# A change to a kernel

A Trainium2 kernel in raw Bass. Each change is traced through the code before it is run; then its result is given, and at the end why.

## The inputs

From the reference program:

~~~python
D_MODEL = 1024
BATCH = 1
SEQ = 512
DEPTH = 1
HEAD_DIM = 64
A_GROUPS = ((128, 1), (512, 4), (2048, 16))
A_HEADS = 4
B_Q_HEADS = 8
B_KV_HEADS = 2
B_GROUP = B_Q_HEADS // B_KV_HEADS
B_WINDOW = 128
C_HEADS = 4
X_HEADS = 4
MEM_LEN = 256
D_FF = -(-8 * D_MODEL // (3 * 256)) * 256
NUM_BUCKETS = 32
MAX_DISTANCE = 2048
BLOCK = 128
N_A_BIAS = len(A_GROUPS) * A_HEADS
N_BIAS_HEADS = N_A_BIAS + B_Q_HEADS
FGATE_BIAS = 3.0
NEG_INF = -1e30
LN_EPS = 1e-5
ALPHA = (2 * DEPTH) ** 0.25
BETA = (8 * DEPTH) ** -0.25
IN_SPLITS = (
    len(A_GROUPS) * A_HEADS * HEAD_DIM,
    len(A_GROUPS) * A_HEADS * HEAD_DIM,
    len(A_GROUPS) * A_HEADS * HEAD_DIM,
    B_Q_HEADS * HEAD_DIM,
    B_KV_HEADS * HEAD_DIM,
    B_KV_HEADS * HEAD_DIM,
    C_HEADS * HEAD_DIM,
    C_HEADS * HEAD_DIM,
    C_HEADS * HEAD_DIM,
    C_HEADS,
    3 * D_MODEL,
)
IN_WIDTH = sum(IN_SPLITS)
SPLIT_POINTS = [int(p) for p in np.cumsum(IN_SPLITS)[:-1]]
~~~

The reference program's inputs, by name, type and shape:

~~~text
x: float32 [1, 512, 1024]
mem: float32 [1, 256, 1024]
w_in: float32 [1, 1024, 6916]
b_in: float32 [1, 6916]
attn_sinks: float32 [1, 8]
w_branch_a: float32 [1, 256, 1024]
w_branch_b: float32 [1, 512, 1024]
w_branch_c: float32 [1, 256, 1024]
w_mix_out: float32 [1, 1024, 1024]
ln1_g: float32 [1, 1024]
ln1_b: float32 [1, 1024]
w_xq: float32 [1, 1024, 256]
w_xkv: float32 [1, 1024, 512]
w_xo: float32 [1, 256, 1024]
ln2_g: float32 [1, 1024]
ln2_b: float32 [1, 1024]
w_ffn_in: float32 [1, 1024, 5632]
w_ffn_out: float32 [1, 2816, 1024]
ln3_g: float32 [1, 1024]
ln3_b: float32 [1, 1024]
rel_bias: float32 [32, 20]
~~~

## The kernel

This version passes the check below. Parts that the changes do not touch are left out, as marked.

~~~python
from contextlib import ExitStack
import numpy as np
import concourse.bass as bass
from concourse import mybir
from concourse.alu_op_type import AluOpType as ALU
F32 = mybir.dt.float32
F32R = mybir.dt.float32r
BF16 = mybir.dt.bfloat16
ACT = mybir.ActivationFunctionType
P = 128
D = 1024
SEQ = 512
MEM = 256
DH = 64
KT = D // P
TT = SEQ // P
N_AH, N_G = 4, 3
N_BH, N_BKV, N_CH, N_XH = 8, 2, 4, 4
D_FF = 2816
# ... lines 20 to 29 left out
GATES = 3844
# ... lines 31 to 60 left out
T_QA, T_KA, T_KC, T_QB, T_N = 0, 6, 12, 16, 22
T_KB, T_QC, T_MASK, T_RECIP, T_WIDE = T_KA, T_KA + 2, T_KC + 2, T_QA + 2, T_QA + 4
# ... lines 63 to 67 left out
PVBC = 18
PQB = 22
PG = 31
PM = 63
# ... lines 72 to 74 left out
PXO = 77
PF = 79
PO = PF + 2 * (D_FF // P)
P_END = PO + D_FF // P
N_PAIR = D // 256
FF_T = D_FF // P
FF_PAIR = FF_T // 2
FRONT = ([("piece", 18), ("scores", 0), ("piece", 19), ("scores", 1), ("piece", 20), ("scores", 2), ("piece", 21),
          ("scores", 3), ("piece", 22), ("piece", 23), ("piece", 24), ("forward", 0), ("piece", 25), ("piece", 26),
# ... lines 84 to 94 stand in the diff
N_GROUP_PAIRS = 22
C_AT = [0, 128, 384, 768]
C_SCORES_AT = [10, 12, 14, 16]
# ... lines 98 to 108 left out
def make_jobs():
    jobs = []
    for h in range(N_AH):
        base, pair, part = 2048 * h, h - h % 2, h % 2
        even, odd = head_units(pair), head_units(pair + 1)
# ... lines 114 to 116 left out
        for at, kind, b0, first in ((1, "A1", 896, True), (3, "A2", 1408, False)):
# ... lines 118 to 131 left out
        pair, at = h - h % 2, [2048 * h + a for a in C_AT]
# ... lines 133 to 156 left out
    order, split = [], PVBC
# ... lines 158 to 167 left out
        first = 2 * j - 7 if j < 8 else C_SCORES_AT[j - 8]
# ... lines 169 to 171 left out
def build_layer(nc, A, out):
    JOBS = make_jobs() + make_cross_jobs()
# ... lines 174 to 196 left out
    for n, (j, g) in enumerate(group_list):
        kind, h, first, last = JOBS[j][1][g][2:]
        key = (j, "A12" if kind in ("A1", "A2") else kind, h)
# ... lines 200 to 222 left out
    w_f1 = A["w_ffn_in"][0].rearrange("(k p) n -> p k n", p=P)
# ... lines 224 to 227 left out
    with ExitStack() as ctx:
        def sem(name):
            return ctx.enter_context(nc.semaphore(name))
        def sb(name, shape, dt=F32, stack=None):
            return (stack or ctx).enter_context(nc.sbuf_tensor(name, shape, dt))
        sb("pad_base", [P, 96])
        raw = [sb(f"raw{i}", [P, 2048]) for i in range(2)]
        w_hi = [sb(f"w_hi{i}", [P, 1024], F32R) for i in range(2)]
        w_lo = [sb(f"w_lo{i}", [P, 1024], F32R) for i in range(2)]
# ... lines 237 to 242 stand in the diff
        sink = sb("sink", [P, N_BH])
        neg_sink = sb("neg_sink", [P, N_BH])
# ... lines 245 to 253 left out
        with ExitStack() as st:
# ... lines 255 to 266 left out
            cum3 = sb("cum3", [P, TT, 3, N_CH], F32, st)
            cparts = sb("cparts", [P, TT, N_CH, 3], BF16, st)
# ... lines 269 to 274 stand in the diff
        with ExitStack() as st:
            memt_hi = sb("memt_hi", [P, KT, MEM], F32R, st)
# ... lines 277 to 283 stand in the diff
            vbc = sb("vbc", [P, TT, VBC_N], F32, st)
            sb("pad_vbc", [P, LINE_PAD], F32, st)
# ... lines 286 to 291 left out
        with ExitStack() as st:
# ... lines 293 to 305 left out
            sb("hold_p", [P, 4 * 2048 - TT * D - 3 * SEG_N - P - N_BIAS - (SEG_N + 1) // 2 - 3 * N_BIAS - P // 2], F32, st)
# ... lines 307 to 309 left out
            moved = sb("moved", [P, TT * 2 * 24], F32, st)
            shift = sb("shift", [P, 896], BF16, st)
# ... lines 312 to 317 stand in the diff
                sg = sb("sg", [P, 6, 512], F32, st)
                mt = sb("mt", [P, 3, 512], F32, st)
            with ExitStack() as st:
# ... lines 321 to 323 left out
                with ExitStack() as st2:
# ... lines 325 to 338 left out
                xr = sb("xr", [P, SEQ], F32, st)
                xm = sb("xm", [P, SEQ], F32, st)
                sb("pad_c", [P, 2 * KT * SEQ + PAD_V - N_XH // 2 * MEM - 2 * N_XH * DH - 6 * 1024 - 3 * SEQ], F32, st)
                qx = sb("qx", [P, 2, SEQ], F32, st)
                probx = sb("probx", [P, 2, 2048], F32, st)
                ptx = sb("ptx", [P, PT_SLOTS, 512], F32, st)
                ox_hi = sb("ox_hi", [P, 2, SEQ], F32R, st)
# ... lines 346 to 352 stand in the diff
        first_hi, first_lo = sem("first_hi"), sem("first_lo")
        hi_done, lo_done, piece_done = sem("hi_done"), sem("lo_done"), sem("piece_done")
        x_in = {turn: sem(f"x_in{turn[0]}_{turn[1]}") for turn in X_TURNS}
        mem_in, small_in, resid_in = sem("mem_in"), sem("small_in"), sem("resid_in")
        table_src, one_hot_ready, rel_ready = sem("table_src"), sem("one_hot_ready"), sem("rel_ready")
        const_ready = sem("const_ready")
        turned, turn_hi, turn_lo = sem("turned"), sem("turn_hi"), sem("turn_lo")
        mem_turned, mem_hi, mem_lo = sem("mem_turned"), sem("mem_hi"), sem("mem_lo")
        seg_ps, seg_ready, seg_out, table_in = sem("seg_ps"), sem("seg_ready"), sem("seg_out"), sem("table_in")
# ... lines 362 to 373 left out
        abs_ready, act_f, lparts_ready, cum_ps, cum_ready, cumt_ps, cumt_out = (
            sem("abs_ready"), sem("act_f"), sem("lparts_ready"), sem("cum_ps"), sem("cum_ready"), sem("cumt_ps"), sem("cumt_out"))
        o_hi_done, o_lo_done = sem("o_hi_done"), sem("o_lo_done")
        o_ab_hi, o_ab_lo = sem("o_ab_hi"), sem("o_ab_lo")
        sig_done, merged_even, merged_odd = sem("sig_done"), sem("merged_even"), sem("merged_odd")
        merge_step, ffn_step = sem("merge_step"), sem("ffn_step")
        var_done = sem("var_done")
        half_norm = sem("half_norm")
        rows_done, y_done, mean_done, sq_done, rstd_done, norm_done, gb_in = (
            sem("rows_done"), sem("y_done"), sem("mean_done"), sem("sq_done"), sem("rstd_done"), sem("norm_done"), sem("gb_in"))
# ... lines 384 to 389 stand in the diff
                return 48 + h * TT + t
# ... lines 391 to 431 left out
        def split_slot(p):
            for first, n, hi, lo in ((PM + 2, 4, x_hi, x_lo), (PKX, 2, k_hi, k_lo), (PXQ, 2, c_hi, c_lo), (PXO + 1, 1, k_hi, k_lo)):
                if first <= p < first + n:
                    return hi[:, p - first, :], lo[:, p - first, :]
            if p == PXO:
# ... lines 437 to 446 stand in the diff
            if PM + 6 <= p < PM + 8:
                return p - 5
            if PKX <= p < PXQ:
                return PM
            if PXQ <= p < PVX or p == PXO:
                return PM + 8
            if PVX <= p < PXO:
                return p - 5
            if p == PXO + 1:
                return PKX + 1
            if PF <= p < PF + 2:
                return p - 3
            if PF + 2 <= p < PF + 4:
                return PXQ + 2
            if PO + FF_T - N_TAIL <= p < PO + FF_T - 2:
                return PO
            if PO + FF_T - 2 <= p:
                return p - 5
            return p - 1
        def raw_piece(p):
            hi, lo = split_slot(p)
            i, slot = piece_place(p)
# ... lines 469 to 482 left out
        def piece_place(p):
            c = chunk_of(p)
            first = 2 * c if p <= PQB + 4 else 2 * c - 1
# ... lines 486 to 488 left out
        def chunk_loads(c):
            r = raw[c % 2]
            k8 = r[:, :].rearrange("p (k c) -> p k c", k=KT)
# ... lines 492 to 497 left out
            if p < PVBC:
                n0 = 256 * (c - 3)
# ... lines 500 to 505 left out
            if c < 13:
                n0 = QB + 256 * (c - 11)
# ... lines 508 to 510 left out
            if c < 16:
                n0 = QC + 256 * (c - 14)
# ... lines 513 to 523 left out
        CG, CM, CF, CO = 16, 32, 40, 40 + 2 * FF_PAIR
        arrivals = [0, 0]
        arrive_at = {}
        for c in range(CO + FF_PAIR):
            n_dma = 6 // 2 if CG <= c < CM and (c - CG) % 4 == 3 else len(chunk_loads(c)) if c < CG or CM <= c < CF else 1
# ... lines 529 to 534 stand in the diff
            first_chunk = raw[0][:, :].rearrange("p (k c) -> p k c", k=KT)
            for n, (t, hf) in enumerate(X_TURNS):
                if t < 2:
                    cols = slice(512 * hf, 512 * hf + 512)
                    sp.dma_start(x_nat[:, t, cols], A["x"][0, t * P:(t + 1) * P, cols]).then_inc(x_in[t, hf], 16)
                elif hf == 0:
                    sp.dma_start(x_nat[:, t, :], A["x"][0, t * P:(t + 1) * P, :]).then_inc(x_in[t, hf], 16)
                if n == 0:
                    sp.dma_start(first_chunk[:, 0:4, :], chunk_loads(0)[0][1][:, 0:4, :]).then_inc(first_in, 16)
# ... lines 544 to 579 left out
            for i in range(N_PAIR):
                for q in range(4):
                    sp.wait_ge(lo_done, i * 8 + (PG + 2 * q - 2))
                    k8 = raw[q % 2][:, :].rearrange("p (k c) -> p k c", k=KT)
                    if q < 3:
                        n0 = GATES + q * D + i * 256
# ... lines 586 to 589 left out
            for c in range(CM, CF):
                load(c)
                if c == CM:
                    sp.wait_ge(o_ab_lo, N_OUT_AB)
                    sp.wait_ge(o_lo_done, KT - N_OUT_AB)
                    sp.dma_start(resid[:, :, :], A["x"][0].rearrange("(t p) n -> p t n", p=P)).then_inc(resid_in, 16)
                    for i, w in enumerate(("ln1_g", "ln1_b")):
                        sp.dma_start(gb[:, i, :], A[w][0:1, :].to_broadcast([P, D])).then_inc(gb_in, 16)
# ... lines 598 to 616 stand in the diff
            for c in range(2):
                sp.wait_ge(norm_done, 3 * TT + c)
                cols = slice(512 * c, 512 * c + 512)
                sp.dma_start(out[0, (TT - 1) * P:, cols], resid[:, TT - 1, cols]).then_inc(stored, 16)
            sp.wait_ge(stored, 16 * (TT + 1))
        @block.gpsimd
        def _(pool):
# ... lines 624 to 686 left out
            for m in range(N_OUT_AB):
# ... lines 688 to 693 left out
                pool.tensor_tensor(o_lo[:, m, :], qk[:, OUT_TILES[m], :], o_hi[:, m, :].bitcast(F32),
                                   ALU.subtract).then_inc(o_ab_lo, 1)
            def widen_cross(pair):
                c = stat_col("X", 2 * pair, 0)
                pool.wait_ge(rsum_ready, N_OUT - N_AH + pair + 1)
                if pair:
                    pool.wait_ge(recip_ps, N_OUT - N_AH + 1)
# ... lines 701 to 711 stand in the diff
        def _(act):
# ... lines 713 to 720 stand in the diff
                t, hf = n // 2, n % 2
                act.wait_ge(turned, count + 1)
                act.copy(xt_hi[:, 4 * hf:4 * hf + 4, t * P:(t + 1) * P],
                         ps[:, 2 * t + hf, :].rearrange("p (k c) -> p k c", k=4)).then_inc(turn_hi, 1)
            def first_split(q):
                act.wait_ge(first_in, 16)
                cols = slice(512 * q, 512 * q + 512)
                act.copy(w_hi[0][:, cols], raw[0][:, cols]).then_inc((first_hi, hi_done)[q], 1)
# ... lines 729 to 733 left out
            def exps(j, b):
                units = JOBS[j][0][b]
                first = bank_units_end[(j, b)] - len(units)
# ... lines 737 to 909 left out
            split(PF + 2)
            split(PF + 3)
            square(TT + 2)
# ... lines 913 to 942 stand in the diff
        @block.vector
        def _(dve):
# ... lines 945 to 948 left out
                dve.wait_ge(dve_step, chain[0])
# ... lines 950 to 956 stand in the diff
                t, hf = n // 2, n % 2
                dve.wait_ge(turn_hi, count + 1)
                at = (slice(None), slice(4 * hf, 4 * hf + 4), slice(t * P, (t + 1) * P))
                dve.tensor_tensor(xt_lo[at], ps[:, 2 * t + hf, :].rearrange("p (k c) -> p k c", k=4),
                                  f32(xt_hi[at]), ALU.subtract).then_inc(turn_lo, 1)
            def first_rest(q):
                dve.wait_ge((first_hi, hi_done)[q], 1)
# ... lines 964 to 1230 left out
            def gate_iteration(i, last):
                for q in range(8):
                    if 0 < q < 7:
                        gate_rest(i, q + 1, 0)
                    if q >= 6:
# ... lines 1236 to 1261 left out
                        dve.tensor_tensor(ml, mt[:, 0, :], f32(mh), ALU.subtract).then_inc(merge_step, 1)
            gate_iteration(0, False)
            with dve.Fori(1, N_PAIR - 1) as i:
                gate_iteration(i, False)
            gate_iteration(N_PAIR - 1, True)
            def norm_sums(n, halves=(0, 1)):
                t = n % TT
                if n == 0:
                    dve.wait_ge(resid_in, 16)
                for c in halves:
                    if (t, c) == (TT - 1, 1):
                        dve.wait_ge(piece_done, (PM + KT, PXO + 2, P_END)[n // TT])
                    else:
                        dve.wait_ge(rows_done, (2 * TT - 1) * (n // TT) + 2 * t + c + 1)
                    v = resid[:, t, c * 512:(c + 1) * 512]
                    dve.scalar_tensor_tensor(out=v, in0=v, scalar=ALPHA, in1=ps[:, 2 * t + c, :], op0=ALU.mult, op1=ALU.add,
                                             accum_out=row_sum[:, t, c:c + 1]).then_inc(y_done, 1)
# ... lines 1279 to 1281 left out
                dve.tensor_scalar(neg_mean[:, t:t + 1], row_sum[:, t, 0:1], row_sum[:, t, 1:2], -1.0 / D, ALU.add,
                                  ALU.mult).then_inc(mean_done, 1)
# ... lines 1284 to 1398 left out
            rest_of(PF + 3)
            norm_gamma(TT + 3)
# ... lines 1401 to 1439 stand in the diff
                if t < TT - 1:
                    norm_out(2 * TT + t)
# ... lines 1442 to 1445 left out
        def _(pe):
            def mm3(dst, a_hi, a_lo, b_hi, b_lo, start, stop):
                pe.matmul(dst, a_hi, b_hi, start=start, stop=False)
                pe.matmul(dst, a_lo, b_hi, start=False, stop=False)
                return pe.matmul(dst, a_hi, b_lo, start=False, stop=stop)
            def tile_piece(p, bank, a_hi=xt_hi, a_lo=xt_lo, cols=slice(0, SEQ), at=0, signal=True, ks=range(KT)):
                wh, wl = (w.rearrange("p (k c) -> p k c", k=KT) for w in split_slot(p))
# ... lines 1453 to 1463 left out
            def v_piece(p, k0, nk, cols, place, pick, x_hi=xt_hi, x_lo=xt_lo, tiles=TT):
                s = p % 2
                wh, wl = (w[s][:, 0:nk * cols].rearrange("p (k c) -> p k c", k=nk) for w in (w_hi, w_lo))
                for kk in range(nk):
                    k = k0 + kk
                    for t in range(tiles):
                        bank, c0, first, last = place(t)
# ... lines 1471 to 1725 left out
            def gate_iteration(i, first=False):
# ... lines 1727 to 1739 left out
                for b in range(2):
# ... lines 1741 to 1747 left out
                    wh, wl = (w[p % 2][:, :].rearrange("p (k c) -> p k c", k=KT) for w in (w_hi, w_lo))
# ... lines 1749 to 1755 left out
            def rows_part(p, k, t, n, a_hi, a_lo, start, stop):
                w_h, w_l = split_slot(p)
                cols = slice(n * 512, (n + 1) * 512)
                rows = slice(t * P, (t + 1) * P)
                return mm3(ps[:, 2 * t + n, :], a_hi[:, k, rows], a_lo[:, k, rows], w_h[:, cols], w_l[:, cols], start, stop)
            def rows_tail(p0, n_k, n_tail, t, a_hi, a_lo, ready=None, halves=(0, 1), part=slice(0, None)):
# ... lines 1762 to 1768 stand in the diff
                            ins = rows_part(p0 + k, k, t, n, a_hi, a_lo, k == 0, k == n_k - 1)
                            if k == n_k - 1:
# ... lines 1771 to 1884 left out
            def by_part(q, x, ks, at):
                c_h, c_l = (w.rearrange("p (k c) -> p k c", k=KT) for w in split_slot(PF + q))
                cols = slice(at, at + 256)
                dst = ps[:, q, cols]
# ... lines 1889 to 1905 left out
            for q in range(2, 4):
                pe.wait_ge(lo_done, PF + q + 1)
# ... lines 1908 to 1910 left out
            by_part(0, xt_hi, range(4), 256)
            pe.wait_ge(turn_hi, 4 * TT + 8)
            by_part(0, xt_hi, range(4, KT), 256)
            pe.wait_ge(turn_lo, 4 * TT + 8)
# ... lines 1915 to 1940 stand in the diff
            for t in range(TT):
                rows_tail(PO, FF_T, N_TAIL, t, h_hi, h_lo, lambda k: pe.wait_ge(h_done, k + 1))
def v_piece_two(pe, p, w_hi, w_lo, x_hi, x_lo, ps, k0, tiles, place, mm3, pick, part=range(4)):
    wh, wl = (w[p % 2][:, :].rearrange("p (k c) -> p k c", k=4) for w in (w_hi, w_lo))
    for kk in part:
        k = k0 + kk
        for t in tiles:
            bank, c0 = place(t)
            a_hi, a_lo = pick(x_hi, k, t), pick(x_lo, k, t)
            dst = ps[:, bank, c0:c0 + 256]
            first = k == 0 and c0 == 0
# ... lines 1952 to 1969 left out
~~~

## The check

Each version is built for the chip and then run in the instruction-level simulator with its race detector on. The run must end, and the outputs must be finite and agree with the reference within bounds. A version can fail by a data race, a semaphore race, a deadlock, NaN or inf, wrong values, a read of memory that it has not written, or a refusal by the build. The simulator fills memory that was never written with NaN and refuses most reads of bytes that still belong to an earlier tile. The race detector takes semaphore waits and drains, with what follows from them, as order. Queue order serves between TensorE's matmuls and transposes, except in the row-tile case below; on another engine it does not order a compute instruction's write after an earlier compute instruction's read, whatever the distance. It also counts as data races, when nothing orders them, two engines on one PSUM bank and 32-partition quadrant, reads included; two matmuls from different row tiles of one tiling mode into one bank and quadrant; and two Pool instructions in which different Q7 cores both read or both write the same 16 partitions, the cores being counted from each operand's start partition. A wait on an engine's compute instruction covers its earlier compute instructions. Most reads of SBUF or PSUM bytes last written under another tensor's name are refused, padding included.

## Change 1, to the kernel above

~~~diff
--- before.py
+++ after.py
@@ -84,11 +84,27 @@
           ("piece", 27), ("back", 0), ("piece", 28), ("piece", 29), ("turns", 0), ("piece", 30)])
 AMID_SCORES = 24
 GATE_AHEAD = 2
-MIX_ORDER = [2, 3, 0, 1]
+OUT_ORDER = [0, 2, 1, 3]
+N_BLOCK = 2 * (D_FF // P // 2 - 1)
 X_TURNS = [(0, 0), (1, 0), (0, 1), (1, 1), (2, 0), (2, 1), (3, 0), (3, 1)]
 X_BANK = (2, 3, 4, 5, 6, 7, 2, 3)
 BY_HALVES = (TT, TT + 1)
 N_TAIL = 6
+def products_in_order():
+    order = []
+    for n in range(N_BLOCK):
+        order.append(("P1", n))
+        if n:
+            order.append(("P4", n - 1))
+        order.append(("P5", n))
+        if n:
+            order.append(("P3", n - 1))
+        order += [("P6", n), ("P2", n), ("P7", n)]
+    return order + [("P4", N_BLOCK - 1), ("P3", N_BLOCK - 1)]
+PRODUCT = {key: m for m, key in enumerate(products_in_order())}
+LAST = N_BLOCK - 1
+def counted(p):
+    return p if p < PO else p - 2 * N_BLOCK
 def band_at(t):
     return 0 if t == 0 else P + (t - 1) * 256
 N_SELF = 12
@@ -237,6 +253,8 @@
         xt_hi = sb("xt_hi", [P, KT, SEQ], F32R)
         xt_lo = sb("xt_lo", [P, KT, SEQ], F32R)
         ident = sb("ident", [P, P])
+        with ExitStack() as st:
+            u_a = sb("u_a", [P, 512], F32, st)
         spread = sb("spread", [P, 516], BF16)
         upper = sb("upper", [P, 256], BF16)
         bias_t = sb("bias_t", [P, 54])
@@ -269,6 +287,8 @@
             gates_t = sb("gates_t", [P, SEQ], BF16, st)
             pick = sb("pick", [P, 2, N_CH // 2], BF16, st)
             sb("pad_line", [P, PAD_LINE], F32, st)
+        with ExitStack() as st:
+            s3_lo = sb("s3_lo", [P, D], F32R, st)
         norm_part = sb("norm_part", [P, D])
         zero = sb("zero", [P, 256])
         sb("hold_small", [P, HOLD_SMALL - 256])
@@ -277,7 +297,9 @@
             memt_lo = sb("memt_lo", [P, KT, MEM], F32R, st)
         sa = sb("sa", [P, 2, 512])
         ht = sb("ht", [P, 512])
-        sb("hold_mem", [P, 2 * KT * MEM - 3 * 512])
+        s1_hi = sb("s1_hi", [P, D], F32R)
+        s1_lo = sb("s1_lo", [P, D], F32R)
+        w_t1 = sb("w_t1", [P, 4, P])
         with ExitStack() as st:
             qk = sb("qk", [P, T_N, SEQ], F32, st)
             va = sb("va", [P, TT, 768], F32, st)
@@ -312,6 +334,10 @@
         PAD_V = TT * (768 + VBC_N) - KT * SEQ + LINE_PAD
         with ExitStack() as keep:
             resid = sb("resid", [P, TT, D], F32, keep)
+            with ExitStack() as st:
+                s2_hi = sb("s2_hi", [P, D], F32R, st)
+                s2_lo = sb("s2_lo", [P, D], F32R, st)
+                w_t2 = sb("w_t2", [P, 4, P], F32, st)
             gb = sb("gb", [P, 2, D], F32, keep)
             squares = sb("squares", [P, D], BF16, keep)
             with ExitStack() as st:
@@ -346,7 +372,11 @@
                 ox_lo = sb("ox_lo", [P, 2, SEQ], F32R, st)
             with ExitStack() as st:
                 h_hi = sb("h_hi", [P, FF_T, SEQ], F32R, st)
+                with ExitStack() as st2:
+                    sb("hold_h", [P, 6 * SEQ], F32, st2)
+                    sums = sb("sums", [P, 8, 4, 256], F32, st2)
                 h_lo = sb("h_lo", [P, FF_T, SEQ], F32R, st)
+                s3_hi = sb("s3_hi", [P, D], F32R, st)
         ps = ctx.enter_context(nc.psum_tensor("ps", [P, 8, 512], F32))
         raw_in = [sem(f"raw_in{i}") for i in range(2)]
         first_in = sem("first_in")
@@ -384,6 +414,16 @@
         memkv_out, xq_ps, xq_out, zero_ready = sem("memkv_out"), sem("xq_ps"), sem("xq_out"), sem("zero_ready")
         xm_done, ox_hi_done, oxl_done = sem("xm_done"), sem("ox_hi_done"), sem("oxl_done")
         silu_done, h_done = sem("silu_done"), sem("h_done")
+        half_in = [sem(f"half_in{i}") for i in range(2)]
+        left_sum, sum_done, sum3_done, sum_hi, sum_lo = (
+            sem("left_sum"), sem("sum_done"), sem("sum3_done"), sem("sum_hi"), sem("sum_lo"))
+        right_sum = sem("right_sum")
+        t1_done, t2_done, t3_done, t4_done = sem("t1_done"), sem("t2_done"), sem("t3_done"), sem("t4_done")
+        op_hi, op_lo, prod_done = sem("op_hi"), sem("op_lo"), sem("prod_done")
+        seed_done, u2_done, u3_done, c22_done, c12_done = (
+            sem("seed_done"), sem("u2_done"), sem("u3_done"), sem("c22_done"), sem("c12_done"))
+        silu0_done, silu1_done = sem("silu0_done"), sem("silu1_done")
+        m0_done, m1_done, hh_done = sem("m0_done"), sem("m1_done"), sem("hh_done")
         stored = sem("stored")
         def stat_col(kind, h, t):
             if kind == "X":
@@ -437,10 +477,55 @@
                 return c_hi[:, 2, :], c_lo[:, 2, :]
             if PF + 2 <= p < PF + 4:
                 return c_hi[:, PF + 3 - p, :], c_lo[:, PF + 3 - p, :]
+            if p == PO:
+                return s1_hi[:, :], s1_lo[:, :]
             if PO + FF_T - N_TAIL <= p < PO + FF_T - 2:
                 i = 2 * (p - (PO + FF_T - N_TAIL))
                 return (x[:, i:i + 2, :].rearrange("p k c -> p (k c)") for x in (xt_hi, xt_lo))
             return w_hi[p % 2][:, :], w_lo[p % 2][:, :]
+        def quarter(x):
+            return x[:, :].rearrange("p (k c) -> p k c", k=4)
+        def x_sum(j, part):
+            if j == 4:
+                return (xt_hi, xt_lo)[part][:, 0:4, 256:512]
+            return quarter(((s1_hi, s1_lo), (s2_hi, s2_lo), (s3_hi, s3_lo))[j - 1][part])
+        def left_operand(kind, part):
+            x = (xt_hi, xt_lo)[part]
+            if kind == "P1":
+                return x[:, 0:4, 0:256]
+            if kind == "P2":
+                return x[:, 4:8, 0:256]
+            if kind == "P4":
+                return x[:, 4:8, 256:512]
+            return x_sum({"P5": 1, "P6": 2, "P7": 3, "P3": 4}[kind], part)
+        F11, F12, F21, F22, SUM1, SUM2, SUM3, SUM4 = (sums[:, i, :, :] for i in range(8))
+        def w_quarter(n, row, col):
+            k8 = raw[n % 2][:, :].rearrange("p (k c) -> p k c", k=KT)
+            return k8[:, 4 * row:4 * row + 4, P * col:P * col + P]
+        def right_operand(kind, n):
+            if kind == "P1":
+                return w_quarter(n, 0, 0)
+            if kind == "P2":
+                return w_quarter(n, 1, 0)
+            if kind == "P3":
+                return w_quarter(n, 1, 1)
+            if kind == "P5":
+                return w_t1[:, :, :]
+            if kind == "P7":
+                return w_quarter(n, 0, 1)
+            return w_t2[:, :, :]
+        def op_slot(m, part):
+            w = (w_hi, w_lo)[part][m % 4 // 2]
+            return quarter(w[:, 512 * (m % 2):512 * (m % 2) + 512])
+        def bank_a(n):
+            return ps[:, 4 + 2 * (n % 2), 0:256]
+        def bank_b(n):
+            return ps[:, 5 + 2 * (n % 2), 0:256]
+        def bank_c(n):
+            return ps[:, 2 + n % 2, 256:512]
+        def held(n):
+            return u_a if n % 2 == 0 else ht
+        LO, HI = slice(0, 256), slice(256, 512)
         def slot_spent(p):
             if PM + 2 <= p < PM + 6:
                 return PM
@@ -529,6 +614,7 @@
             arrivals[c % 2] += 16 * n_dma
             arrive_at[c] = arrivals[c % 2]
         G_ARR = [32, 64]
+        F_IN = [arrive_at[CF - 2], arrive_at[CF - 1]]
         block = ctx.enter_context(nc.Block())
         @block.sync
         def _(sp):
@@ -598,19 +684,31 @@
             sp.wait_ge(norm_done, TT)
             for i, w in enumerate(("ln2_g", "ln2_b")):
                 sp.dma_start(gb[:, i, :], A[w][0:1, :].to_broadcast([P, D])).then_inc(gb_in, 16)
-            for i in range(FF_PAIR):
-                for q in range(2):
-                    sp.wait_ge(lo_done, i * 4 + (PF + 2 * q - 2))
-                    n0 = i * 256 + q * D_FF
-                    sp.dma_start(raw[q][:, :].rearrange("p (k c) -> p k c", k=KT),
-                                 w_f1[:, :, n0:n0 + 256]).then_inc(raw_in[q], 16)
-            sp.wait_ge(norm_done, 2 * TT)
-            for i, w in enumerate(("ln3_g", "ln3_b")):
-                sp.dma_start(gb[:, i, :], A[w][0:1, :].to_broadcast([P, D])).then_inc(gb_in, 16)
+            for q in range(2):
+                sp.wait_ge(lo_done, PF + 2 * q - 2)
+                sp.dma_start(raw[q][:, :].rearrange("p (k c) -> p k c", k=KT),
+                             w_f1[:, :, q * D_FF:q * D_FF + 256]).then_inc(raw_in[q], 16)
+            for n in range(N_BLOCK):
+                q = n % 2
+                if n < 2:
+                    sp.wait_ge(lo_done, PF + 2 * q + 2)
+                else:
+                    sp.wait_ge(op_lo, PRODUCT["P3", n - 2] + 1)
+                k8 = raw[q][:, :].rearrange("p (k c) -> p k c", k=KT)
+                n0 = (1 + n // 2) * 256 + q * D_FF
+                sp.dma_start(k8[:, 0:4, :], w_f1[:, 0:4, n0:n0 + 256]).then_inc(half_in[q], 16)
+                sp.dma_start(k8[:, 4:8, :], w_f1[:, 4:8, n0:n0 + 256]).then_inc(raw_in[q], 16)
             for n in range(FF_PAIR):
-                sp.wait_ge(lo_done, PO + 2 * n - 2)
+                if n < 2:
+                    sp.wait_ge(op_lo, PRODUCT["P3", LAST - 1 + n] + 1)
+                else:
+                    sp.wait_ge(lo_done, counted(PO + 2 * n - 2))
                 sp.dma_start(raw[n % 2][:, :].rearrange("p (k c) -> p k c", k=2),
                              w_f2[:, 2 * n:2 * n + 2, :]).then_inc(raw_in[n % 2], 16)
+                if n == 1:
+                    sp.wait_ge(prod_done, PRODUCT["P6", LAST] + 1)
+                    for i, w in enumerate(("ln3_g", "ln3_b")):
+                        sp.dma_start(gb[:, i, :], A[w][0:1, :].to_broadcast([P, D])).then_inc(gb_in, 16)
             for t in range(TT - 1):
                 sp.wait_ge(norm_done, 2 * TT + t + 1)
                 sp.dma_start(out[0, t * P:(t + 1) * P, :], resid[:, t, :]).then_inc(stored, 16)
@@ -701,11 +799,31 @@
                 by_head = rsum[:, c:c + 2 * TT].rearrange("p (h t) -> p t h", t=TT)
                 pool.tensor_copy(xw[:, :, :].rearrange("p t (h d) -> p t h d", h=2),
                                  by_head.unsqueeze(3).to_broadcast([P, TT, 2, DH])).then_inc(recip_wide, 1)
+            def left_sums():
+                pool.wait_ge(turn_lo, 4 * TT + 4)
+                pool.tensor_tensor(F11, xt_hi[:, 0:4, LO].bitcast(F32), xt_lo[:, 0:4, LO].bitcast(F32), ALU.add).then_inc(left_sum, 1)
+                pool.tensor_tensor(F12, xt_hi[:, 4:8, LO].bitcast(F32), xt_lo[:, 4:8, LO].bitcast(F32), ALU.add).then_inc(left_sum, 1)
+                pool.wait_ge(left_sum, 1)
+                pool.wait_ge(right_sum, 1)
+                pool.tensor_tensor(SUM3, F11, F21, ALU.subtract).then_inc(sum3_done, 1)
+            def weight_sums(n):
+                pool.wait_ge(half_in[n % 2], 16 * (1 + n // 2))
+                if n:
+                    pool.wait_ge(t2_done, n)
+                    pool.wait_ge(op_lo, PRODUCT["P5", n - 1] + 1)
+                pool.tensor_tensor(w_t1[:, :, :], w_quarter(n, 0, 1), w_quarter(n, 0, 0), ALU.subtract).then_inc(t1_done, 1)
+                pool.wait_ge(raw_in[n % 2], F_IN[n % 2] + 16 * (2 + n // 2))
+                pool.wait_ge(t1_done, n + 1)
+                pool.tensor_tensor(w_quarter(n, 0, 1), w_quarter(n, 1, 1), w_quarter(n, 0, 1), ALU.subtract).then_inc(t3_done, 1)
             for n in range(3 * TT):
                 t = n % TT
                 if n == TT:
                     widen_cross(0)
                     widen_cross(1)
+                if n == 2 * TT:
+                    left_sums()
+                    for b in range(N_BLOCK):
+                        weight_sums(b)
                 pool.wait_ge(var_done, n + 1)
                 pool.tensor_tensor(rstd[:, t:t + 1], var[:, t:t + 1], half[:, 0:1], ALU.pow).then_inc(rstd_done, 1)
         @block.scalar
@@ -713,8 +831,12 @@
             def split(p):
                 c = chunk_of(p)
                 act.wait_ge(raw_in[c % 2], arrive_at[c])
-                if p >= 2:
-                    act.wait_ge(piece_done, slot_spent(p))
+                if p == PO:
+                    act.wait_ge(prod_done, PRODUCT["P5", LAST] + 1)
+                elif PO < p < PO + 3 or PO + FF_T - N_TAIL <= p < PO + FF_T - 2:
+                    act.wait_ge(prod_done, PRODUCT["P7", LAST] + 1 if p == PO + 1 else len(PRODUCT))
+                elif p >= 2:
+                    act.wait_ge(piece_done, counted(slot_spent(p)) if p < PO else counted(slot_spent(p) + 2) - 2)
                 src, hi, _ = raw_piece(p)
                 act.copy(hi, src).then_inc(hi_done, 1)
             def turn_drain(n, count):
@@ -913,30 +1035,109 @@
             square(TT + 3)
             turn_tile(2, 2)
             turn_tile(2, 3)
-            F_BASE = [arrive_at[CF - 2], arrive_at[CF - 1]]
-            def ffn_split(i, q, wrap):
-                p = PF + q
-                slot = (q // 2) % 2
-                act.wait_ge(raw_in[slot], (i + wrap) * 16 + (F_BASE[slot] + 16))
-                act.wait_ge(piece_done, (i + wrap) * 4 + (p - 1))
-                v = raw[slot][:, :].rearrange("p (k c) -> p k c", k=KT)[:, :, (q % 2) * P:(q % 2 + 1) * P]
-                act.copy(w_hi[p % 2][:, :].rearrange("p (k c) -> p k c", k=KT), v).then_inc(hi_done, 1)
-            def ffn_iteration(i, first=False, last=False):
-                for q in range(4):
-                    if last and q == 3:
-                        split(PO)
-                    elif not (first and q < 3):
-                        ffn_split(i, (q + 1) % 4, (q + 1) // 4)
-                    if q < 2:
-                        act.wait_ge(piece_done, i * 4 + (PF + q + 1))
-                        if not first:
-                            act.wait_ge(h_done, i * 2)
-                        act.activation(sa[:, q, :], ps[:, q, :], ACT.Silu).then_inc(silu_done, 1)
-            ffn_iteration(0, first=True)
-            with act.Fori(1, FF_PAIR - 1) as i:
-                ffn_iteration(i)
-            ffn_iteration(FF_PAIR - 1, last=True)
-            for n in range(1, FF_T):
+            def first_silu(q):
+                act.wait_ge(piece_done, PF + q + 1)
+                act.activation(sa[:, q, :], ps[:, q, :], ACT.Silu).then_inc(silu_done, 1)
+            def sum_round(j):
+                if j == 3:
+                    act.wait_ge(sum3_done, 1)
+                else:
+                    act.wait_ge(sum_done, min(j, 3))
+                if j == 4:
+                    act.wait_ge(piece_done, PF + 4)
+                act.copy(x_sum(j, 0), (SUM1, SUM2, SUM3, SUM4)[j - 1]).then_inc(sum_hi, 1)
+            def op_round(kind, n):
+                if n > LAST:
+                    return
+                m = PRODUCT[kind, n]
+                if kind == "P1":
+                    act.wait_ge(half_in[n % 2], 16 * (1 + n // 2))
+                elif kind in ("P2", "P3"):
+                    act.wait_ge(raw_in[n % 2], F_IN[n % 2] + 16 * (2 + n // 2))
+                else:
+                    act.wait_ge({"P5": t1_done, "P6": t2_done, "P7": t3_done, "P4": t4_done}[kind], n + 1)
+                if m >= 4:
+                    act.wait_ge(prod_done, m - 3)
+                else:
+                    act.wait_ge(piece_done, PF + 2)
+                act.copy(op_slot(m, 0), right_operand(kind, n)).then_inc(op_hi, 1)
+            def seed(n):
+                act.wait_ge(prod_done, PRODUCT["P1", n] + 1)
+                if n < 2:
+                    act.wait_ge(h_done, n + 1)
+                elif n % 2:
+                    act.wait_ge(m0_done, 2 * (n // 2))
+                act.copy(bank_c(n), bank_a(n)).then_inc(seed_done, 1)
+            def hold_u2(n):
+                act.wait_ge(prod_done, PRODUCT["P6", n] + 1)
+                if n % 2:
+                    act.wait_ge(h_done, 2 * (n // 2) + 2)
+                act.copy(held(n)[:, LO], bank_c(n)).then_inc(u2_done, 1)
+            def hold_u3(n):
+                act.wait_ge(prod_done, PRODUCT["P7", n] + 1)
+                act.copy(held(n)[:, HI], bank_c(n)).then_inc(u3_done, 1)
+            def silu_left(n):
+                act.wait_ge(prod_done, PRODUCT["P2", n] + 1)
+                act.wait_ge(h_done, n + 1)
+                act.activation(sa[:, 0, LO], bank_a(n), ACT.Silu).then_inc(silu0_done, 1)
+            def silu_right(n):
+                act.wait_ge(prod_done, PRODUCT["P4", n] + 1)
+                act.activation(sa[:, 0, HI], bank_c(n), ACT.Silu).then_inc(silu0_done, 1)
+            def silu_second(n):
+                act.wait_ge(c22_done, n + 1)
+                act.wait_ge(c12_done, n + 1)
+                if n == 0:
+                    act.wait_ge(h_done, 2)
+                else:
+                    act.wait_ge(m1_done, n // 2)
+                act.activation(sa[:, 1, :], u_a[:, :], ACT.Silu).then_inc(silu1_done, 1)
+            def round_first(j):
+                act.wait_ge(m0_done, 2 * j + 2)
+                act.copy(h_hi[:, 2 * j + 2, :], sa[:, 0, :]).then_inc(hh_done, 1)
+            def round_second(j):
+                act.wait_ge(m1_done, j + 1)
+                act.copy(h_hi[:, 2 * j + 3, :], ht[:, :]).then_inc(hh_done, 1)
+            def ffn_block(n):
+                odd, j = n % 2, n // 2 - 1
+                if n:
+                    hold_u3(n - 1)
+                    op_round("P3", n - 1)
+                seed(n)
+                op_round("P6", n)
+                if odd:
+                    silu_right(n - 1)
+                op_round("P2", n)
+                op_round("P7", n)
+                if not odd and n:
+                    round_first(j)
+                hold_u2(n)
+                op_round("P1", n + 1)
+                if odd:
+                    silu_second(n - 1)
+                else:
+                    silu_left(n)
+                op_round("P4", n)
+                op_round("P5", n + 1)
+                if not odd and n:
+                    round_second(j)
+            first_silu(0)
+            sum_round(1)
+            first_silu(1)
+            sum_round(2)
+            op_round("P1", 0)
+            op_round("P5", 0)
+            sum_round(3)
+            for n in range(N_BLOCK):
+                ffn_block(n)
+                if n == 0:
+                    sum_round(4)
+            split(PO)
+            hold_u3(LAST)
+            op_round("P3", LAST)
+            split(PO + 1)
+            round_first(LAST // 2)
+            round_second(LAST // 2)
+            for n in range(2, FF_T):
                 split(PO + n)
             for t in range(TT):
                 square(2 * TT + t)
@@ -950,7 +1151,7 @@
             def f32(ap):
                 return ap.bitcast(F32)
             def rest_of(p):
-                dve.wait_ge(hi_done, p + 1)
+                dve.wait_ge(hi_done, counted(p) + 1)
                 src, hi, lo = raw_piece(p)
                 dve.tensor_tensor(lo, src, f32(hi), ALU.subtract).then_inc(lo_done, 1)
             def turn_drain(n, count):
@@ -1401,39 +1602,114 @@
             norm_end(TT + 3)
             turn_tile(2, 2)
             turn_tile(2, 3)
-            def ffn_rest(i, q, wrap):
-                p = PF + q
-                slot, s = (q // 2) % 2, p % 2
-                dve.wait_ge(hi_done, (i + wrap) * 4 + (p + 1))
-                v = raw[slot][:, :].rearrange("p (k c) -> p k c", k=KT)[:, :, (q % 2) * P:(q % 2 + 1) * P]
-                dve.tensor_tensor(w_lo[s][:, :].rearrange("p (k c) -> p k c", k=KT), v,
-                                  f32(w_hi[s][:, :]).rearrange("p (k c) -> p k c", k=KT), ALU.subtract).then_inc(lo_done, 1)
-            def ffn_iteration(i, first=False, last=False):
-                for q in range(4):
-                    if last and q == 3:
-                        rest_of(PO)
-                    elif not (first and q < 3):
-                        ffn_rest(i, (q + 1) % 4, (q + 1) // 4)
-                    if q >= 2:
-                        b = q - 2
-                        dve.wait_ge(piece_done, i * 4 + (PF + q + 1))
-                        dve.wait_ge(silu_done, i * 2 + (b + 1))
-                        at = bass.ds(i * 1024 + b * 512, 512)
-                        hh = h_hi[:, :, :].rearrange("p k c -> p (k c)")[:, at]
-                        hl = h_lo[:, :, :].rearrange("p k c -> p (k c)")[:, at]
-                        if not (first and b == 0):
-                            dve.wait_ge(ffn_step, i * 4 + 2 * b)
-                            dve.wait_ge(h_done, i * 2 + b)
-                        dve.tensor_tensor(ht[:, :], ps[:, 2 + b, :], sa[:, b, :], ALU.mult).then_inc(ffn_step, 1)
-                        dve.wait_ge(ffn_step, i * 4 + (2 * b + 1))
-                        dve.tensor_copy(hh, ht[:, :]).then_inc(ffn_step, 1)
-                        dve.wait_ge(ffn_step, i * 4 + (2 * b + 2))
-                        dve.tensor_tensor(hl, ht[:, :], f32(hh), ALU.subtract).then_inc(h_done, 1)
-            ffn_iteration(0, first=True)
-            with dve.Fori(1, FF_PAIR - 1) as i:
-                ffn_iteration(i)
-            ffn_iteration(FF_PAIR - 1, last=True)
-            for n in range(1, FF_T):
+            def first_hidden(b):
+                dve.wait_ge(piece_done, PF + b + 3)
+                dve.wait_ge(silu_done, b + 1)
+                if b:
+                    dve.wait_ge(h_done, 1)
+                dve.tensor_tensor(ht[:, :], ps[:, 2 + b, :], sa[:, b, :], ALU.mult).then_inc(ffn_step, 1)
+                dve.wait_ge(ffn_step, 2 * b + 1)
+                dve.tensor_copy(h_hi[:, b, :], ht[:, :]).then_inc(ffn_step, 1)
+                dve.wait_ge(ffn_step, 2 * b + 2)
+                dve.tensor_tensor(h_lo[:, b, :], ht[:, :], f32(h_hi[:, b, :]), ALU.subtract).then_inc(h_done, 1)
+            def sum_rest(j):
+                dve.wait_ge(sum_hi, j)
+                dve.tensor_tensor(x_sum(j, 1), (SUM1, SUM2, SUM3, SUM4)[j - 1], f32(x_sum(j, 0)), ALU.subtract).then_inc(sum_lo, 1)
+            def op_rest(kind, n):
+                if n > LAST:
+                    return
+                m = PRODUCT[kind, n]
+                dve.wait_ge(op_hi, m + 1)
+                dve.tensor_tensor(op_slot(m, 1), right_operand(kind, n), f32(op_slot(m, 0)), ALU.subtract).then_inc(op_lo, 1)
+            def weight_t2(n):
+                dve.wait_ge(t1_done, n + 1)
+                dve.wait_ge(raw_in[n % 2], F_IN[n % 2] + 16 * (2 + n // 2))
+                if n:
+                    dve.wait_ge(op_lo, PRODUCT["P4", n - 1] + 1)
+                dve.tensor_tensor(w_t2[:, :, :], w_quarter(n, 1, 1), w_t1[:, :, :], ALU.subtract).then_inc(t2_done, 1)
+            def weight_t4(n):
+                dve.wait_ge(op_lo, PRODUCT["P6", n] + 1)
+                dve.tensor_tensor(w_t2[:, :, :], w_quarter(n, 1, 0), w_t2[:, :, :], ALU.subtract).then_inc(t4_done, 1)
+            def add_c22(n):
+                dve.wait_ge(u3_done, n + 1)
+                dve.tensor_tensor(held(n)[:, HI], bank_b(n), held(n)[:, HI], ALU.add).then_inc(c22_done, 1)
+            def add_c12(n):
+                dve.wait_ge(prod_done, PRODUCT["P3", n] + 1)
+                dve.wait_ge(u2_done, n + 1)
+                dve.tensor_tensor(held(n)[:, LO], bank_b(n), held(n)[:, LO], ALU.add).then_inc(c12_done, 1)
+            def times_left(j):
+                dve.wait_ge(prod_done, PRODUCT["P2", 2 * j + 1] + 1)
+                dve.wait_ge(silu0_done, 2 * j + 1)
+                dve.tensor_tensor(sa[:, 0, LO], bank_a(1), sa[:, 0, LO], ALU.mult).then_inc(m0_done, 1)
+            def times_right(j):
+                dve.wait_ge(prod_done, PRODUCT["P4", 2 * j + 1] + 1)
+                dve.wait_ge(silu0_done, 2 * j + 2)
+                dve.tensor_tensor(sa[:, 0, HI], bank_c(1), sa[:, 0, HI], ALU.mult).then_inc(m0_done, 1)
+            def times_second(j):
+                dve.wait_ge(c22_done, 2 * j + 2)
+                dve.wait_ge(c12_done, 2 * j + 2)
+                dve.wait_ge(silu1_done, j + 1)
+                dve.tensor_tensor(ht[:, :], ht[:, :], sa[:, 1, :], ALU.mult).then_inc(m1_done, 1)
+            def hidden_rest(j, second):
+                f = 2 * j + 2 + second
+                dve.wait_ge(hh_done, f - 1)
+                dve.tensor_tensor(h_lo[:, f, :], ht[:, :] if second else sa[:, 0, :], f32(h_hi[:, f, :]),
+                                  ALU.subtract).then_inc(h_done, 1)
+            def ffn_block(n):
+                odd, j = n % 2, n // 2 - 1
+                if n:
+                    add_c22(n - 1)
+                    op_rest("P3", n - 1)
+                weight_t2(n)
+                op_rest("P6", n)
+                if not odd and n:
+                    times_right(j)
+                if odd and n > 1:
+                    hidden_rest(j, 1)
+                op_rest("P2", n)
+                op_rest("P7", n)
+                weight_t4(n)
+                if n:
+                    add_c12(n - 1)
+                op_rest("P1", n + 1)
+                if not odd and n:
+                    times_second(j)
+                op_rest("P4", n)
+                if not odd and n:
+                    hidden_rest(j, 0)
+                op_rest("P5", n + 1)
+                if odd:
+                    times_left(n // 2)
+            dve.tensor_tensor(F21, f32(xt_hi[:, 0:4, HI]), f32(xt_lo[:, 0:4, HI]), ALU.add).then_inc(right_sum, 1)
+            dve.tensor_tensor(F22, f32(xt_hi[:, 4:8, HI]), f32(xt_lo[:, 4:8, HI]), ALU.add).then_inc(right_sum, 1)
+            dve.wait_ge(right_sum, 2)
+            dve.tensor_tensor(SUM1, F21, F22, ALU.add).then_inc(sum_done, 1)
+            dve.wait_ge(left_sum, 2)
+            dve.wait_ge(sum_done, 1)
+            dve.tensor_tensor(SUM2, SUM1, F11, ALU.subtract).then_inc(sum_done, 1)
+            dve.wait_ge(sum_done, 2)
+            dve.tensor_tensor(SUM4, F12, SUM2, ALU.subtract).then_inc(sum_done, 1)
+            sum_rest(1)
+            first_hidden(0)
+            op_rest("P1", 0)
+            op_rest("P5", 0)
+            sum_rest(2)
+            for n in range(N_BLOCK):
+                ffn_block(n)
+                if n == 0:
+                    first_hidden(1)
+                    sum_rest(3)
+                    sum_rest(4)
+            rest_of(PO)
+            add_c22(LAST)
+            op_rest("P3", LAST)
+            times_right(LAST // 2)
+            add_c12(LAST)
+            rest_of(PO + 1)
+            times_second(LAST // 2)
+            hidden_rest(LAST // 2, 0)
+            hidden_rest(LAST // 2, 1)
+            for n in range(2, FF_T):
                 rest_of(PO + n)
             for t in range(TT):
                 norm_sums(2 * TT + t)
@@ -1762,7 +2038,7 @@
                 ks = range(n_k - n_tail, n_k)[part]
                 if t == 0:
                     for k in ks:
-                        pe.wait_ge(lo_done, p0 + k + 1)
+                        pe.wait_ge(lo_done, counted(p0 + k) + 1)
                         if ready:
                             ready(k)
                         for n in range(2):
@@ -1915,26 +2191,59 @@
             by_part(0, xt_lo, range(KT), 256).then_inc(piece_done, 1)
             for q in range(1, 4):
                 tile_piece(PF + q, q, cols=slice(256, 512), at=256)
-            def ffn_piece(i, q):
-                p = PF + q
-                pe.wait_ge(lo_done, i * 4 + (p + 1))
-                wh, wl = (w[p % 2][:, :].rearrange("p (k c) -> p k c", k=KT) for w in (w_hi, w_lo))
-                for k in range(KT):
-                    ins = mm3(ps[:, q, :], wh[:, k, :], wl[:, k, :], xt_hi[:, k, :], xt_lo[:, k, :], k == 0, k == KT - 1)
-                ins.then_inc(piece_done, 1)
-            with pe.Fori(1, FF_PAIR) as i:
-                for q in range(4):
-                    if q == 0:
-                        pe.wait_ge(silu_done, i * 2)
-                    if q == 2:
-                        pe.wait_ge(h_done, i * 2)
-                    ffn_piece(i, q)
+            def product(kind, n):
+                m = PRODUCT[kind, n]
+                pe.wait_ge(op_lo, m + 1)
+                if n == 0 and kind in ("P5", "P6", "P7", "P3"):
+                    pe.wait_ge(sum_lo, {"P5": 1, "P6": 2, "P7": 3, "P3": 4}[kind])
+                if kind == "P1" and n >= 2:
+                    if n % 2:
+                        pe.wait_ge(m0_done, 2 * (n // 2) - 1)
+                    else:
+                        pe.wait_ge(silu0_done, n - 1)
+                elif kind == "P5" and n >= 2:
+                    pe.wait_ge(c12_done, n - 1)
+                elif kind == "P6":
+                    pe.wait_ge(seed_done, n + 1)
+                elif kind == "P7":
+                    pe.wait_ge(u2_done, n + 1)
+                elif kind == "P4":
+                    pe.wait_ge(u3_done, n + 1)
+                elif kind == "P3":
+                    pe.wait_ge(c22_done, n + 1)
+                w_h, w_l = op_slot(m, 0), op_slot(m, 1)
+                x_h, x_l = left_operand(kind, 0), left_operand(kind, 1)
+                dst = (bank_a if kind in ("P1", "P2") else bank_b if kind in ("P5", "P3") else bank_c)(n)
+                clear = kind in ("P1", "P5")
+                for k in range(4):
+                    pe.matmul(dst, w_h[:, k, :], x_h[:, k, :], start=clear and k == 0, stop=False, skip_group_check=True)
+                    pe.matmul(dst, w_l[:, k, :], x_h[:, k, :], start=False, stop=False, skip_group_check=True)
+                    ins = pe.matmul(dst, w_h[:, k, :], x_l[:, k, :], start=False, stop=k == 3, skip_group_check=True)
+                ins.then_inc(prod_done, 1)
+            for n in range(N_BLOCK):
+                product("P1", n)
+                if n:
+                    product("P4", n - 1)
+                product("P5", n)
+                if n:
+                    product("P3", n - 1)
+                product("P6", n)
+                product("P2", n)
+                product("P7", n)
+            product("P4", LAST)
+            product("P3", LAST)
             for k in range(FF_T - N_TAIL):
-                pe.wait_ge(lo_done, PO + k + 1)
+                pe.wait_ge(lo_done, counted(PO + k) + 1)
                 pe.wait_ge(h_done, k + 1)
-                for t in MIX_ORDER:
-                    if k == 0 and t < 2:
-                        pe.wait_ge(h_done, FF_T - 1 + t)
+                for t in OUT_ORDER:
+                    if k == 0 and t == 2:
+                        pe.wait_ge(c12_done, LAST)
+                        pe.wait_ge(silu0_done, LAST)
+                    if k == 0 and t == 1:
+                        pe.wait_ge(silu0_done, LAST + 1)
+                        pe.wait_ge(m0_done, LAST + 1)
+                    if k == 0 and t == 3:
+                        pe.wait_ge(c12_done, LAST + 1)
                     for n in range(2):
                         ins = rows_part(PO + k, k, t, n, h_hi, h_lo, k == 0, False)
                 ins.then_inc(piece_done, 1)
~~~

### Trace

1. The diff, hunk by hunk.
- Constants: `OUT_ORDER`, `N_BLOCK` = 20, `LAST` = 19, `PRODUCT` (140 entries), `counted(p)` (subtracts 40 from `PO` on).
- SBUF: `u_a` laid over `spread` and what follows; `s3_lo` over `norm_part`; `s1_hi`, `s1_lo`, `w_t1` in place of `hold_mem`; `s2_hi`, `s2_lo`, `w_t2` over `gb` and `squares`; `sums` inside the bytes of `h_lo`; `s3_hi` after `h_lo`.
- Semaphores: `half_in`, the sum, weight-sum and operand semaphores, `prod_done`, and the silu, product and hidden ones.
- Helpers: operand slots (quarters of `w_hi`/`w_lo`), `bank_a` (4/6), `bank_b` (5/7), `bank_c` (2/3, columns 256:512), and `held`.
- Sync: two half loads per block, new waits for `w_ffn_out` and the ln3 loads.
- Pool: `left_sums`, `weight_sums`.
- ScalarE, VectorE and TensorE: the FFN loop becomes the first pair plus 20 blocks of seven products; the output product waits on new counts.

2. Algebra. With A = x by sequence half and k half, and B = weight quarters: SUM1 = A21+A22, SUM2 = SUM1-A11, SUM3 = A11-A21, SUM4 = A12-SUM2; T1 = B12-B11, T2 = B22-T1, T3 = B22-B12, T4 = B21-T2. This is the Winograd form with T4 negated. Bank c collects P1+P6+P7+P4 = C21, bank a P1+P2 = C11, `add_c22` takes U3+P5 before P3, and `add_c12` takes U2+P5+P3. Values are right.

3. Space. `s1_hi`+`s1_lo`+`w_t1` is 2560 floats, and the old `hold_mem` was 4096-1536 = 2560. `s2_hi`+`s2_lo`+`w_t2` is 2560, and `gb`+`squares` is 2048+512. `sums` spans 3072 to 11264 of `h_lo`, whose size is 22*512 = 11264. All fit exactly. What lies under the end of `u_a` is in left-out lines, so nothing rests on it.

4. PSUM seed. Does P6, with `start=False`, add onto the ScalarE copy? The Trainium skill's PSUM page says ScalarE writes leave the written bits alone, and that a matmul without the first flag adds where they are set. `tile_piece(PF + q, q, cols=slice(256, 512), at=256)` wrote those columns of banks 2 and 3, and no matmul of the blocks clears those banks. The bits are set, so the seed works.

5. Product order. PRODUCT for n=0: P1=0, P5=1, P6=2, P2=3, P7=4. For n>=1: P1=7n-2, P4(n-1)=7n-1, P5=7n, P3(n-1)=7n+1, P6=7n+2, P2=7n+3, P7=7n+4. ScalarE issues P1(0), P5(0), then per block P3(n-1), P6, P2, P7, P1(n+1), P4(n), P5(n+1). VectorE uses the same sequence, and `op_hi`/`op_lo` agree with it. The order closes.

6. Block 0 trips. `seed(0)` waits `prod_done` 1 and `h_done` 1; `first_hidden(0)` precedes block 0 on VectorE and needs `silu_done` 1, already issued. P6(0) needs `sum_lo` 2, given before block 0. P7(0) needs `sum_lo` 3, given after VectorE's block 0. Does that block anything? ScalarE within block 0 needs at most `prod_done` 4 (P2), for `silu_left(0)` and P5(1) (m=7), so both engines leave block 0. `silu_left(0)` waits `h_done` 1, which is met.

7. Block 1 trips. `hold_u3(0)` needs `prod_done` 5, and `sum_rest(3)` is past. `seed(1)` needs `h_done` 2, given by `first_hidden(1)` before VectorE's block 1. `hold_u2(1)` needs `h_done` 2. `silu_second(0)` needs `c22_done` 1, `c12_done` 1 and `h_done` 2, all reachable. On VectorE, `if odd and n > 1` is false, so no `hidden_rest` runs here; `times_left(0)` ends the block. `h_done` stays at 2.

8. Block 2 on ScalarE, in order: `hold_u3(1)`, P3(1), `seed(2)`, P6(2), P2(2), P7(2), `round_first(0)`, `hold_u2(2)`, P1(3), `silu_left(2)`, P4(2), P5(3), `round_second(0)`. `round_first(0)` waits `m0_done` 2: `times_left(0)` gives 1 and `times_right(0)` in VectorE's block 2 gives 2, after P6(2). This passes and gives `hh_done` 1. P1(3) has m=19 and brings `op_hi` to 20. Then `silu_left(2)` runs `act.wait_ge(h_done, n + 1)`, which is `h_done` >= 3.

9. Who brings `h_done` to 3? The increments are `first_hidden` (twice, total 2) and `hidden_rest`. The first `hidden_rest` is `hidden_rest(0, 0)` in VectorE's block 2. Its place is:
`op_rest("P4", n)` and then `if not odd and n: hidden_rest(j, 0)`.
So `op_rest("P4", 2)` comes first. It runs `dve.wait_ge(op_hi, m + 1)` with m = PRODUCT["P4", 2] = 7*3-1 = 20, so `op_hi` >= 21.

10. Can `op_hi` reach 21 without `silu_left(2)`? Only ScalarE's `op_round` increments `op_hi`. Number 21 is `op_round("P4", 2)`, which the printed block puts after `silu_left(n)`. ScalarE's stream halts at its wait for `h_done` 3, and VectorE's at its wait for `op_hi` 21. Each is the other's only source. No other engine increments either semaphore, and program order within each stream fixes the positions. The cycle holds on every schedule.

11. Could VectorE pass through an alternative? `hidden_rest(j, 1)` runs in odd blocks from n=3, later still. The semaphore `h_done` is fresh for the FFN: TensorE waits `h_done` k+1 for 22 tiles, and 2+20 increments give exactly 22, so there are no extra ones. The number 3 is also the logical need, since tile 2's low part reads `sa[:, 0, :]`, which `silu_left(2)` overwrites. The threshold is right, and the position of `hidden_rest(j, 0)` after P4 is what closes the cycle.

12. Remaining places. Operand slots: m>=4 waits `prod_done` m-3, which covers product m-4. The `w_t2` overwrites wait `op_lo` of P4(n-1) and of P6(n). Bank 4/6 reuse waits `silu0_done` n-1 or `m0_done`, and bank 5/7 waits `c12_done` n-1. `seed(n)` for even n over `silu_right(n-2)`'s read is ordered through `op_hi`, `op_lo` and P1(n). `s2` against the ln3 load waits for P6(19).

13. The opening VectorE adds of F21 and F22 read `xt_lo`, which VectorE's own last drains wrote, without a printed wait. The skill's Vector page says one intervening VectorE instruction removes the stale read it measured. The order of halves inside `turn_tile` is left out, so this is at most possible.

14. Weighing: the ScalarE/VectorE cycle in block 2 is certain from printed lines. The F21/F22 read is only a possibility. The forecast is that the run stops with ScalarE on `h_done` >= 3 and VectorE on `op_hi` >= 21, and TensorE, Pool and sync stall behind them.

Verdict before the run: it deadlocks (chance of passing: 3 in 100).

### Result

The version failed with a data race.

~~~text
RaceCondition: Single-core race (core 0)
READ(xt_lo) without proper synchronization with prior op WRITE(xt_lo) which is DVE instruction #604, but this READ is only synchronized with DVE instructions through #603.
Prior Instruction I-3155 : DVE TensorTensor wait:S[turn_hi]>=21 out=[dt.float32r@xt_lo_set+256:[[4096, 128], [512, 4], [1, 128]]] in=[dt.float32@ps_set+2048:[[4096, 128], [1, 512]], dt.float32@xt_hi_set+256:[[4096, 128], [512, 4], [1, 128]]] op=AluOpType.subtract  update:S[turn_lo]++1
Current Instruction I-3162 : DVE TensorTensor out=[dt.float32@sums_set+2048:[[8192, 128], [1, 1024]]] in=[dt.float32@xt_hi_set+256:[[4096, 128], [512, 4], [1, 256]], dt.float32@xt_lo_set+256:[[4096, 128], [512, 4], [1, 256]]] op=AluOpType.add  update:S[right_sum]++1
Prior Instruction Traceback:
  File 
~~~

## Trying a fix

Step 13 found it: I-3162 forms F21 from `xt_lo` without a wait, while I-3155 (#604, `turn_lo` 21) wrote part of it; order reaches #603. F22 needs the same wait, to 4*TT+8. Steps 8-11's cycle lies behind it, so `hidden_rest(j, 0)` moves before P4.

~~~diff
--- before.py
+++ after.py
@@ -1675,10 +1675,10 @@
                 if not odd and n:
                     times_second(j)
+                    hidden_rest(j, 0)
                 op_rest("P4", n)
-                if not odd and n:
-                    hidden_rest(j, 0)
                 op_rest("P5", n + 1)
                 if odd:
                     times_left(n // 2)
+            dve.wait_ge(turn_lo, 4 * TT + 8)
             dve.tensor_tensor(F21, f32(xt_hi[:, 0:4, HI]), f32(xt_lo[:, 0:4, HI]), ALU.add).then_inc(right_sum, 1)
             dve.tensor_tensor(F22, f32(xt_hi[:, 4:8, HI]), f32(xt_lo[:, 4:8, HI]), ALU.add).then_inc(right_sum, 1)
~~~

TensorE already waits for `turn_lo` 24, and VectorE's own earlier drains supply it, so the wait orders both adds and cannot block. `hidden_rest(0, 0)` needs only `hh_done` 1 from `round_first(0)`, which precedes `silu_left(2)`; `h_done` 3 then frees ScalarE to issue P4(2). The order of the `h_done` increments is kept. The overlays above left-out bytes, such as `u_a` and `sums`, remain the main risk. Chance of passing: 72 in 100.

The patched version deadlocked.

~~~text
DeadlockException: Deadlock detected!
simulate(): machine quiescent with 12 timeline(s) still parked — deadlock:
  The program has branches, so an instruction said to be still to come may never run.
  Core 0: DVE is stuck at I-3921 (TensorScalarPtr, kernel.py:1478): piece_done (Sem107) is 105 and must be >= 145. Everything found on this core that adds to it has run; PE I-9347 (Matmult, kernel.py:1726) is the last in program order.
  Core 0: PE is stuck at I-9356 (EventSemaphore, just after kernel.py:1726): barrier_Pool_Activation_PE_DVE_SP_release (Sem97) is 0 and must be >= 1. PL I-9363 (EventSemaphore) would add 4, but comes 4 instructions after I-584, where PL is stuck.
  Core 0: PL is stuck at I-584 (TensorTensor, kernel.py:828): var_done (Sem175) is 11 and must be >= 12. ACT I-2165 (Activation, kernel.py:995) would add 1,
~~~

### A second try, on top of the first

The first try's race is gone, and the FFN cycle of steps 8-11 with it: TensorE has run to its last `piece_done` increment. A fault that these hid now shows. VectorE at I-3921 waits for `piece_done` 145 and finds 105. `P_END` is 79 + 44 + 22 = 145, and `norm_sums` waits for it uncounted at tile 3, half 1 of the last norm. The change moved blocks 1 to 20 to `prod_done`, so only 4 of the 44 `PF` pieces still count: 79 + 4 + 22 = 105. `counted` subtracts those 2 * `N_BLOCK` = 40 elsewhere, but this wait was missed. Pool, at `var_done` 11 of 12, stalls behind it, and TensorE stands at the end barrier; the message is cut after ScalarE's name. The repair is `counted(P_END)`; `PM + KT` and `PXO + 2` lie before the FFN and stay.

~~~diff
--- before.py
+++ after.py
@@ -1472,5 +1472,5 @@
                 for c in halves:
                     if (t, c) == (TT - 1, 1):
-                        dve.wait_ge(piece_done, (PM + KT, PXO + 2, P_END)[n // TT])
+                        dve.wait_ge(piece_done, (PM + KT, PXO + 2, counted(P_END))[n // TT])
                     else:
                         dve.wait_ge(rows_done, (2 * TT - 1) * (n // TT) + 2 * t + c + 1)
~~~

`counted(P_END)` is 105, exactly the total that TensorE reaches with its last matmul, so the wait still guards the last half bank and can pass. Everything found that adds to `piece_done` had run, so no other wait in TensorE's stream is short. After it come only the last tile's norm and its two stores, whose counts the change leaves alone. Wrong values remain possible, since no run has yet reached the comparison. Chance of passing: 88 in 100.

The patched version passed the check.

The run bears out `counted(P_END)` = 105 together with both edits of the first try; neither of those was tested alone, and the patched version was not run on a chip. The fault is cured with no product, overlay or load given up. At most F21 waits for one half more than its columns need. One wording is off: "blocks 1 to 20" are `n` = 0 to 19, since `for n in range(N_BLOCK)` starts at 0.

## Why change 1 failed

The rule for the race comes from the check: on VectorE only a semaphore wait or a drain, with what follows from it, orders a read after the engine's own write. A wait on `turn_hi` orders VectorE after ScalarE, not after its own subtraction. Before the change the printed readers of these late halves were TensorE's pieces, behind its wait for `4 * TT + 8`.

The traced cycle and the hang that the second run reported have rules of their own. Two in-order streams that each wait for an increment placed later in the other cannot proceed. A threshold must also not exceed what is added in all, and where each increment adds 1, as on `piece_done`, a wait for the last increment must equal the total: `P_END` fitted while every FFN piece incremented `piece_done`.

For the chip the race is unclear. The Trainium skill's Vector page says the pipeline flush after each VectorE op does not make a same-engine read-after-write safe, but also that one intervening VectorE op removed the measured stale read. By the wait counts, writes 22 to 24 stand between I-3155 and the F21 add. Not run on a chip.

The trace in hindsight. Step 13 found the spot and dismissed it as "at most possible". It used the skill page's remark about one intervening instruction, a chip measurement, as if it bound the race detector. The order of halves did not matter, since every order leaves late writes uncovered.

Step 14 then ranked by certainty but ignored that the adds run before block 0, ahead of the block 2 cycle. The cycle of steps 8 to 11 recounts correctly, but the failing version stopped before reaching it. No run had it alone, as both tries already carried the moved `hidden_rest(j, 0)`.

No step visited `norm_sums`. Step 1 noted that `counted` subtracts 40 from `PO` on, yet step 12, on the remaining places, did not follow that subtraction to every wait on `piece_done`. The second run hung there.

To carry over. When a change adds a VectorE read of a buffer that VectorE itself wrote shortly before, look for a wait or a drain that orders the read after the last write to the bytes it reads; a wait on the writer's own completion semaphore at that write's count does. A measured chip distance does not satisfy this race detector. When a change removes increments of a semaphore, recount every later wait on it, those outside the diff included.
